# A change to a kernel

A Trainium2 kernel in Tile for eight cores. Each change is traced through the code before it is run; then its result is given, and at the end why.

## The inputs

From the reference program:

~~~python
D_MODEL = 2048
BATCH = 1
SEQ = 256
DEPTH = 1
N_META = 16
GRID_W = 64
C_HY = 1024
HY_ORDER = 2
HY_EMB = 33
HY_HID = 64
SHORT_K = 3
C_FN = 1024
FN_GROUPS = 4
C_NA = 1024
NA_HEADS = 16
NA_HEAD_DIM = C_NA // NA_HEADS
NA_KH_MAX = 8
NA_KW = 16
NA_QB = 16
NA_KU = 32
N_BRANCH = 3
EPS = 1e-6
NEG_INF = -1e30
SPLIT_SIZES = ((HY_ORDER + 1) * C_HY, C_HY, C_FN, C_FN, 3 * C_NA, C_NA, N_BRANCH * D_MODEL)
N_IN = sum(SPLIT_SIZES)
kernel_name = 'hybrid_hyena_fnet_natten_encoder'
_drawn_inputs = setup_float32
def setup_float32(seed: int = 0) -> dict:
    key = jax.random.key(0)
    ks = jax.random.split(key, 24)
    def nrm(k, shape, std):
        return std * jax.random.normal(k, shape, jnp.float32)
    L = SEQ + N_META
    decay0 = jnp.linspace(math.log(1e-2) / 1.5, math.log(1e-2) / 0.3, C_HY, dtype=jnp.float32)
    return {
        'x': nrm(ks[0], (BATCH, SEQ, D_MODEL), 1.0),
        'meta_tokens': nrm(ks[1], (N_META, D_MODEL), 1.0),
        'norm_g': 1.0 + nrm(ks[2], (DEPTH, D_MODEL), 0.02),
        'w_in': nrm(ks[3], (DEPTH, D_MODEL, N_IN), D_MODEL ** -0.5),
        'hy_conv_w': nrm(ks[4], (DEPTH, SHORT_K, (HY_ORDER + 1) * C_HY), SHORT_K ** -0.5),
        'hy_conv_b': nrm(ks[5], (DEPTH, (HY_ORDER + 1) * C_HY), 0.02),
        'hy_flt_w1': nrm(ks[6], (DEPTH, HY_EMB, HY_HID), HY_EMB ** -0.5),
        'hy_flt_b1': nrm(ks[7], (DEPTH, HY_HID), 0.1),
        'hy_flt_w2': nrm(ks[8], (DEPTH, HY_HID, HY_HID), HY_HID ** -0.5),
        'hy_flt_b2': nrm(ks[9], (DEPTH, HY_HID), 0.1),
        'hy_flt_w3': nrm(ks[10], (DEPTH, HY_HID, HY_HID), HY_HID ** -0.5),
        'hy_flt_b3': nrm(ks[11], (DEPTH, HY_HID), 0.1),
        'hy_flt_w4': nrm(ks[12], (DEPTH, HY_HID, HY_ORDER * 2 * C_HY), 0.5 * L ** -0.5),
        'hy_flt_freq': 1.0 + nrm(ks[13], (DEPTH, HY_HID), 0.1),
        'hy_decay': jnp.broadcast_to(decay0, (DEPTH, HY_ORDER, 2, C_HY)) + nrm(ks[14], (DEPTH, HY_ORDER, 2, C_HY), 0.1),
        'hy_skip': nrm(ks[15], (DEPTH, HY_ORDER, C_HY), 0.5),
        'na_rpb': nrm(ks[16], (DEPTH, NA_HEADS, 2 * NA_KH_MAX - 1, 2 * NA_KW - 1), 0.1),
        'na_meta_bias': nrm(ks[17], (DEPTH, NA_HEADS, N_META), 0.1),
        'w_branch_a': nrm(ks[18], (DEPTH, C_HY, D_MODEL), C_HY ** -0.5),
        'w_branch_b': nrm(ks[19], (DEPTH, C_FN, D_MODEL), C_FN ** -0.5),
        'w_branch_c': nrm(ks[20], (DEPTH, C_NA, D_MODEL), C_NA ** -0.5),
        'w_out': nrm(ks[21], (DEPTH, D_MODEL, D_MODEL), D_MODEL ** -0.5),
        'final_g': 1.0 + nrm(ks[22], (D_MODEL,), 0.02),
    }
def setup_float32(seed=0):
    import zlib
    import numpy as np
    out = dict(_drawn_inputs(seed))
    spreads = {}
    factors = {'norm_g': 4.802,
     'hy_conv_b': 3.776,
     'na_rpb': 50.936,
     'na_meta_bias': 173.157,
     'final_g': 22.656}
    for name, (base, spread) in spreads.items():
        noise = np.random.default_rng([zlib.crc32(name.encode()), seed]).standard_normal(out[name].shape)
        drawn = base * np.exp(spread * noise) if base else spread * noise
        out[name] = jnp.asarray(drawn.astype(out[name].dtype))
    for name, factor in factors.items():
        out[name] = (out[name] * factor).astype(out[name].dtype)
    return out
def setup_inputs():
    return {k: jnp.asarray(v).astype(jnp.bfloat16) for k, v in setup_float32(0).items()}
~~~

## The kernel

This version passes the check below. Parts that the changes do not touch are left out, as marked.

~~~python
import math
import ml_dtypes
import numpy as np
from concourse import bass, mybir
from concourse.replica_groups import get_cc_xor_peer_info
BF = mybir.dt.bfloat16
F32 = mybir.dt.float32
ACT = mybir.ActivationFunctionType
ALU = mybir.AluOpType
AX = mybir.AxisListType
L = 272
NM = 16
P = 128
ALL = ("core_a", "core_b", "hbm")
def input_shard_spec():
    return {
        "hy_decay": (None, None, None, ALL),
        "hy_skip": (None, None, ALL),
        "na_rpb": (None, ALL, None, None),
        "na_meta_bias": (None, ALL, None),
        "w_branch_a": (None, None, ALL),
        "w_branch_b": (None, None, ALL),
        "w_branch_c": (None, None, ALL),
        "w_out": (None, None, ALL),
        "final_g": (ALL,),
    }
def _bf(a):
    return np.ascontiguousarray(a.astype(np.float32).astype(ml_dtypes.bfloat16))
def _constants():
# ... lines 30 to 60 left out
    def main(m):
        n = m.shape[2]
        return _bf(m[:256].reshape(2, 128, 2, n).transpose(1, 0, 2, 3).reshape(128, 4, n))
    def main2(m):
        return _bf(m[:256].reshape(2, 128, -1).transpose(1, 0, 2))
    def block(parts, rows):
        out = np.zeros((rows, parts[0][1].shape[1]))
        for at, m in parts:
            out[at:at + m.shape[0]] = m
        return _bf(out)
# ... lines 71 to 78 left out
    early = np.concatenate([np.concatenate([negt, np.zeros((128, 1), f32)], 1).view(ml_dtypes.bfloat16),
                            _bf(np.eye(128)), _bf(mask), _bf(flip)], axis=1)
    feat = _bf(fpad)
    return dict(three, chm=_bf(chm), early=np.ascontiguousarray(early).view(f32), feat=feat)
def kernel(tc, ins, outs):
    nc = tc.nc
    C = {k: nc.inline_tensor(v, name="cst_" + k) for k, v in _constants().items()}
    pid = nc.sync.partition_id()
    pidp = nc.gpsimd.partition_id()
    out = outs[0]
    win = ins["w_in"].rearrange("o (k p) n -> p (o k) n", p=128)
    groups = [list(range(8))]
    E = mybir.EngineType
    with (
        tc.sbuf_pool(name="sb", bufs=1) as sb,
        tc.sbuf_pool(name="wk", bufs=2) as wk,
        tc.psum_pool(name="pz", bufs=3) as pz,
        tc.psum_pool(name="pt", bufs=2) as pt,
        tc.psum_pool(name="pm", bufs=3) as pm,
        tc.manual_schedule(engines={E.SP, E.Pool, E.PE}),
    ):
        def T(shape, name, dt=BF, tag=None):
            return sb.tile(list(shape), dt, name=name, tag=tag or name)
        mm = nc.tensor.matmul
        x2 = T((128, 2, 2048), "xtok")
        nc.sync.dma_start(out=x2[:, 0, :], in_=ins["x"][0, 0:128, :])
        early = T((128, 164), "early", F32)
        nc.scalar.dma_start(out=early[:], in_=C["early"][:, :])
        gx = T((128, 128), "gx")
        nc.vector.memset(gx[:], 0.0)
        nc.scalar.dma_start(out=gx[0:16, :], in_=bass.AP(ins["norm_g"], 0, [[128, 16], [1, 128]]))
        nc.scalar.dma_start(out=x2[:, 1, :], in_=ins["x"][0, 128:256, :])
        negt = early[:, 0:3]
        ident = early[:].bitcast(BF)[:, 8:136]
        mask = early[:].bitcast(BF)[:, 136:200]
        flip = early[:].bitcast(BF)[:, 200:328]
        feat = T((128, L), "feat")
        feats = feat[0:33, :]
        zt = T((128, 256), "zt")
        nc.vector.memset(zt[:], 0.0)
        xm = T((128, 2048), "xm")
        nc.vector.memset(xm[:], 0.0)
        sm = T((128, 128), "sm")
        nc.vector.memset(sm[:], 0.0)
        wz = {}
        def loadw(key, col, n):
            if key not in wz:
                wz[key] = T((128, 16, n), "wz_" + key, tag="xtok" if key == "mb" else None)
            nc.sync.dma_start(out=wz[key][:], in_=win[:, :, bass.ds(col, n)])
        wz["ma"] = T((128, 16, 256), "wz_ma")
        for a, b in ((0, 4), (4, 8), (8, 16)):
            nc.sync.dma_start(out=wz["ma"][:, a:b, :], in_=win[:, a:b, bass.ds(pid * 256 + 10240, 256)])
        nc.sync.dma_start(out=feat[:], in_=C["feat"][:, :])
        nc.sync.dma_start(out=xm[0:16, :], in_=ins["meta_tokens"][:, :])
        loadw("mc", pid * 256 + 10240 + 4096, 256)
        w2 = T((64, 64), "w2")
        nc.sync.dma_start(out=w2[:], in_=ins["hy_flt_w2"][0, :, :])
        w3 = T((64, 64), "w3")
        nc.sync.dma_start(out=w3[:], in_=ins["hy_flt_w3"][0, :, :])
        loadw("u", pid * 128, 128)
        xT = T((128, 16, L), "xT")
        xTs = T((128, 16, L), "xTs")
        ys = {b: T((128, 256), "ys_" + b) for b in "abc"}
        yg = {b: T((128, 8, 256), "yg_" + b) for b in "abc"}
        ms = [[T((128, 128), "ms%d%d" % (m, t)) for t in range(2)] for m in range(2)]
        mg = [[T((128, 8, 128), "mg%d%d" % (m, t)) for t in range(2)] for m in range(2)]
        fT = [T((128, 384), "fT%d" % i) for i in range(2)]
# ... lines 146 to 149 left out
        with tc.collective(replica_groups=groups, shared_outs=recvs, sems=12) as cc:
            def gather(dst, src, i):
                inc = cc.remote_dma_broadcast_einops(dst, src, remote_sem=cc.sems[i], repeat="R p f -> S p R f")
                cc.wait_inc(cc.sems[i], inc, acquire=[dst])
            w1 = T((33, 64), "w1")
            nc.gpsimd.dma_start(out=w1[:], in_=ins["hy_flt_w1"][0, :, :])
            for i, n in enumerate(("hy_flt_b1", "hy_flt_b2", "hy_flt_b3", "hy_flt_freq")):
                nc.gpsimd.dma_start(out=sm[i:1 + i, 0:64], in_=ins[n][:, :])
            fwd = T((128, 3, 896), "fwd")
            inv = T((128, 2, 2, 384), "inv")
            invr = T((128, 384), "invr")
            seqm = T((128, 2, 2, 256), "seqm")
            seqr = T((128, 256), "seqr")
            Ar = T((128, 128), "Ar")
            mhalf = T((128, 2), "mhalf", F32)
            nc.vector.memset(mhalf[:], -0.5)
            ones = T((128, 128), "ones")
            nc.vector.memset(ones[:], 1.0)
            ssq = T((128, 5), "ssq", F32)
            nc.vector.memset(ssq[:], 1.0)
            sin0 = T((128, 1), "sin0")
            nc.scalar.activation(sin0[:], mhalf[:, 0:1], ACT.Sin)
            pwarm = pt.tile([128, 256], F32, name="pwarm", tag="tp")
            def warm(n):
                for _ in range(n):
                    mm(pwarm[:], zt[:, 0:128], zt[:], start=True, stop=True)
            junk = xTs[:].rearrange("p k t -> p (k t)")
            msq = T((128, 3), "msq", F32)
            rst = T((128, 3), "rst", F32)
            rB = T((128, L), "rB")
            gT = T((128, 16), "gT", F32)
            with tc.manual_schedule(engines={E.DVE, E.Activation}):
                warm(15)
                pgx = pt.tile([128, 128], BF, name="pgx", tag="tp")
                nc.scalar.activation(junk[:, 1024:2048], x2[:, 0, 1024:2048], ACT.Square, accum_out=ssq[:, 1:2])
                for t in range(2):
                    for h in range(2):
                        p = pm.tile([128, 8, 128], BF, name="ptx", tag="mx")
                        for i in range(8):
                            nc.tensor.transpose(p[:, i, :], x2[:, t, (8 * h + i) * 128:(8 * h + i + 1) * 128], ident)
                            if (t, h, i) == (0, 0, 3):
                                nc.tensor.transpose(pgx[:], gx[:], ident)
                                nc.vector.tensor_copy(gT[:], pgx[:, 0:16])
                        lo = 16 + 128 * t
                        if h == 0:
                            for q in range(0, 8, 8 - 4 * t):
                                e = q + 8 - 4 * t
                                nc.vector.tensor_tensor(
                                    xT[:, q:e, lo:lo + 128], p[:, q:e, :],
                                    gT[:, q:e].unsqueeze(2).broadcast_to([128, e - q, 128]), ALU.mult)
                        else:
                            for i in range(8):
                                nc.scalar.activation(xT[:, 8 + i, lo:lo + 128], p[:, i, :], ACT.Copy, scale=gT[:, 8 + i:9 + i])
                nc.vector.scalar_tensor_tensor(
                    junk[:, 0:1024], x2[:, 0, 0:1024], 1.0, x2[:, 0, 0:1024], ALU.mult, ALU.mult, accum_out=ssq[:, 0:1])
                nc.vector.scalar_tensor_tensor(
                    junk[:, 2048:3328], x2[:, 1, 0:1280], 1.0, x2[:, 1, 0:1280], ALU.mult, ALU.mult, accum_out=ssq[:, 2:3])
                nc.scalar.activation(junk[:, 3328:4096], x2[:, 1, 1280:2048], ACT.Square, accum_out=ssq[:, 3:4])
                MAGIC = 12582912.0
                sins = []
                us_ = {}
                def sine_in(i, w, h_in):
                    ph = pm.tile([64, L], F32, name="ph", tag="mx")
                    mm(ph[:], w[:], h_in, start=True, stop=True)
                    u_ = T((64, L), "mlp_u%d" % i, F32, tag="mlp_u")
                    nc.scalar.activation(u_[:], ph[:], ACT.Identity, bias=fqb[:, i:1 + i], scale=fq[:])
                    us_[i] = u_
                def sine_mod(i):
                    u_ = us_[i]
                    r_ = T((64, L), "mlp_r%d" % i, F32, tag="mlp_r")
                    nc.vector.tensor_scalar(r_[:], u_[:], MAGIC, MAGIC, ALU.add, ALU.subtract)
                    nc.vector.tensor_tensor(u_[:], u_[:], r_[:], ALU.subtract)
                def sine_out(i, h_out):
                    sins.append(nc.scalar.activation(h_out, us_[i][:], ACT.Sin, scale=6.2831845))
                hh = [wk.tile([64, L], BF, name="mlp_h") for _ in range(2)]
                xres = T((128, 2, 256), "xres")
                nc.gpsimd.tensor_copy(xres[:], x2[:, :, bass.ds(pidp * 256, 256)])
                nc.gpsimd.memset(fwd[:, 0:2, 560:896], 0.0)
                nc.gpsimd.memset(fwd[:, 2, :], 0.0)
                h3 = T((64, 384), "h3")
                nc.gpsimd.memset(h3[:, 272:384], 0.0)
                nc.gpsimd.memset(inv[:, :, :, 272:384], 0.0)
                nc.gpsimd.memset(invr[:, 272:384], 0.0)
                nc.gpsimd.memset(seqr[:], 0.0)
                nc.gpsimd.memset(Ar[:], 0.0)
                pads = {}
                for n in ("upad", "x1pad", "vT"):
                    pads[n] = T((128, 384), n)
                    nc.gpsimd.memset(pads[n][:, 272:384], 0.0)
                qz = T((128, 2, 256), "qz")
                nc.gpsimd.memset(qz[:], 0.0)
                Vz = T((128, 2, 3, 128), "Vz")
                nc.gpsimd.memset(Vz[:], 0.0)
                pes = T((128, 4, 384), "pes")
                nc.gpsimd.memset(pes[:, :, 272:384], 0.0)
                for i in range(2):
                    nc.gpsimd.memset(fT[i][:, 272 + 32 * i:384], 0.0)
                cv = T((12, 128), "cv")
                nc.sync.dma_start(
                    out=cv[0:9, :],
                    in_=ins["hy_conv_w"].rearrange("o t (b c) -> (o t b) c", c=1024)[:, bass.ds(pid * 128, 128)])
                nc.sync.dma_start(
                    out=cv[9:12, :],
                    in_=ins["hy_conv_b"].rearrange("o (b c) -> (o b) c", c=1024)[:, bass.ds(pid * 128, 128)])
                loadw("x1", pid * 128 + 1024, 128)
                w4 = T((64, 4, 128), "w4")
                nc.sync.dma_start(
                    out=w4[:],
                    in_=ins["hy_flt_w4"].rearrange("o h (q c) -> (o h) q c", c=1024)[:, :, bass.ds(pid * 128, 128)])
                dec = T((128, 512), "dec")
                nc.sync.dma_start(
                    out=dec[:], in_=ins["hy_decay"].rearrange("a o d c -> a (o d c)")[0, :].partition_broadcast(128))
                skip = T((1, 256), "skip")
                nc.sync.dma_start(out=skip[:], in_=ins["hy_skip"].rearrange("a o c -> a (o c)"))
                loadw("fn", pid * 128 + 4096, 128)
                nc.sync.dma_start(out=fwd[:, 0:2, 0:560], in_=C["fwd"][:, :, :])
                nc.sync.dma_start(out=fwd[0:16, 2, 0:560], in_=C["fwd_t"][:, :])
                loadw("x2", pid * 128 + 2048, 128)
                nc.sync.dma_start(out=inv[:, :, :, 0:L].rearrange("p k c j -> p (k c) j"), in_=C["inv"][:, :, :])
                nc.sync.dma_start(out=invr[:, 0:L], in_=C["inv_r"][:, :])
                loadw("hg", pid * 128 + 3072, 128)
                loadw("q", pid * 128 + 6144, 128)
                loadw("k", pid * 128 + 7168, 128)
                rpt = T((128, 2, 256), "rpt")
                for h in range(2):
                    for lo in range(2):
                        nc.sync.dma_start(
                            out=rpt[64 * lo:64 * lo + 64, h, :],
                            in_=bass.AP(ins["na_rpb"], h * 465 + (5 - lo) * 31 - 48, [[1, 64], [1, 256]]))
                mbt = T((128, 2, 16), "mbt")
                nc.sync.dma_start(
                    out=mbt[:].rearrange("p h m -> p (h m)"),
                    in_=ins["na_meta_bias"].rearrange("a h m -> a (h m)")[0, :].partition_broadcast(128))
                loadw("v", pid * 128 + 8192, 128)
                loadw("ng", pid * 128 + 9216, 128)
                nc.sync.dma_start(out=seqm[:].rearrange("p k c j -> p (k c) j"), in_=C["seqm"][:, :, :])
                nc.sync.dma_start(out=seqr[0:64, :], in_=C["seqm_r"][:, :])
                chm = T((128, 2, 256), "chm")
                nc.sync.dma_start(out=chm[:], in_=C["chm"].rearrange("h (k p) n -> h p k n", p=128)[bass.ds(pid % 2, 1), :, :, :].rearrange("h p k n -> (h p) k n"))
                loadw("fg", pid * 128 + 5120, 128)
                loadw("mb", pid * 256 + 10240 + 2048, 256)
                wac = T((128, 16, 256), "wb_ac", tag="xT")
                wb = {"a": wac[:, 0:8], "c": wac[:, 8:16], "b": T((128, 8, 256), "wb_b", tag="xm")}
                for b in "acb":
                    nc.sync.dma_start(out=wb[b][:, :, :], in_=ins["w_branch_" + b].rearrange("o (k p) n -> p (o k) n", p=128))
                def zhalf(p, key, c0, lo, h, src=xTs):
                    for i in range(8 * h, 8 * h + 8):
                        mm(p[:, lo:L], wz[key][:, i, c0:c0 + 128], src[:, i, lo:L], start=(i == 0), stop=(i == 15))
                def zproj(key, c0=0, lo=0, between=None):
                    p = pz.tile([128, L], F32, name="pzt", tag="z")
                    zhalf(p, key, c0, lo, 0)
                    if between:
                        between()
                    zhalf(p, key, c0, lo, 1)
                    return p
                tg = {}
                def gate(p, b, m):
                    t = T((128, 256), "tg_%s%d" % (b, m))
                    nc.scalar.activation(t[:], p[:, 16:L], ACT.Tanh, scale=0.5)
                    tg[b, m] = t
                def merge_gate(b, m, between=None):
                    gate(zproj("m" + b, m * 128, 16, between), b, m)
                def short_conv(p, b, o, lo):
                    cw = lambda t: cvT[:, 3 * t + b:1 + 3 * t + b]
                    acc = wk.tile([128, L], F32, name="cacc")
                    nc.scalar.activation(acc[:, lo:L], p[:, lo:L], ACT.Identity, bias=cvT[:, 9 + b:10 + b], scale=cw(1))
                    a = max(lo, 1)
                    nc.vector.scalar_tensor_tensor(acc[:, a:L], p[:, a - 1:L - 1], cw(0), acc[:, a:L], ALU.mult, ALU.add)
                    nc.vector.scalar_tensor_tensor(o[:, lo:L - 1], p[:, lo + 1:L], cw(2), acc[:, lo:L - 1], ALU.mult, ALU.add)
                    nc.vector.tensor_copy(o[:, L - 1:L], acc[:, L - 1:L])
                def gate2(p, name):
                    th = wk.tile([128, 256], F32, name="gth")
                    nc.scalar.activation(th[:], p[:, 16:L], ACT.Tanh, scale=0.5)
                    g = T((128, 256), name)
                    nc.vector.scalar_tensor_tensor(g[:], th[:], 1.0, p[:, 16:L], ALU.add, ALU.mult)
                    return g
                def to_tok(src, name):
                    p = pt.tile([128, 3, 128], BF, name="ptt", tag="tp")
                    for k in range(3):
                        nc.tensor.transpose(p[:, k, :], src[:, k * 128:(k + 1) * 128], ident)
                    t = T((128, 3, 128), name)
                    nc.scalar.activation(t[:], p[:], ACT.Copy)
                    return t
                def spectrum(v, o):
                    V = wk.tile([128, 2, 384], BF, name="Vs")
                    for c, cols in ((0, (0, 128, 512)), (1, (256, 384))):
                        pv = pm.tile([128, 3, 128], F32, name="pv", tag="mx")
# ... lines 337 to 339 left out
                        n = 128 * len(cols)
                        nc.scalar.activation(V[:, c, 0:n], pv[:].rearrange("p a b -> p (a b)")[:, 0:n], ACT.Copy)
                    t1 = wk.tile([128, 2, 256], BF, name="sp1")
                    t2 = wk.tile([128, 2, 256], BF, name="sp2")
                    kr = Kf[:, 0, o, :, :].rearrange("p a b -> p (a b)").unsqueeze(1).broadcast_to([128, 2, 256])
                    ki = Kf[:, 1, o, :, :].rearrange("p a b -> p (a b)").unsqueeze(1).broadcast_to([128, 2, 256])
                    nc.vector.tensor_tensor(t1[:], V[:, :, 0:256], kr, ALU.mult)
                    nc.vector.tensor_tensor(t2[:], V[:, :, 0:256], ki, ALU.mult)
                    R = wk.tile([128, 5, 128], BF, name="spR")
                    Rf = R[:].rearrange("p a b -> p (a b)")
                    nc.vector.tensor_tensor(Rf[:, 0:256], t1[:, 0, :], t2[:, 1, :], ALU.add)
                    nc.vector.tensor_tensor(Rf[:, 256:512], t1[:, 1, :], t2[:, 0, :], ALU.subtract)
                    nc.vector.tensor_tensor(Rf[:, 512:640], V[:, 0, 256:384], Kr[:, o, :], ALU.mult)
                    return R
                pe_ = {}
                zs = {}
                def early_gate(b, m, h):
                    if h == 0:
                        pe_[b, m] = pz.tile([128, L], F32, name="pzt", tag="z")
                    zhalf(pe_[b, m], "m" + b, m * 128, 16, h, xT)
                def rescale(b, m):
                    zs[b, m] = T((128, 256), "zs_%s%d" % (b, m))
                    nc.vector.tensor_tensor(zs[b, m][:], pe_[b, m][:, 16:L], rB[:, 16:L], ALU.mult)
                early_gate("a", 0, 0)
                early_gate("a", 1, 0)
                pmt = pt.tile([128, 16, 16], BF, name="pmt", tag="tp")
                for i in range(16):
                    nc.tensor.transpose(pmt[:, i, :], xm[0:16, i * 128:(i + 1) * 128], ident[0:16, 0:16])
                nc.scalar.activation(junk[:, 0:2048], xm[:], ACT.Square, accum_out=ssq[:, 4:5])
                early_gate("a", 0, 1)
                nc.vector.tensor_tensor(ssq[:, 0:4:2], ssq[:, 0:4:2], ssq[:, 1:4:2], ALU.add)
                nc.vector.tensor_scalar(msq[:, 0:2], ssq[:, 0:4:2], 1.0 / 2048.0, 1e-6, ALU.mult, ALU.add)
                nc.gpsimd.tensor_tensor(rst[:, 0:2], msq[:, 0:2], mhalf[:], ALU.pow)
                nc.vector.tensor_tensor(
                    xT[:, :, 0:16], pmt[:], gT[:].unsqueeze(2).broadcast_to([128, 16, 16]), ALU.mult)
                early_gate("a", 1, 1)
                psm = pt.tile([128, 128], BF, name="psm", tag="tp")
                nc.tensor.transpose(psm[:], sm[:], ident)
                fb = T((64, 4), "fb", F32)
                nc.vector.tensor_copy(fb[:], psm[0:64, 0:4])
                fq = T((64, 1), "fq", F32)
                nc.vector.tensor_scalar(fq[:], fb[:, 3:4], 1.0 / (2.0 * math.pi), None, ALU.mult)
                fqb = T((64, 3), "fqb", F32)
                nc.vector.tensor_scalar(fqb[:], fb[:, 0:3], fq[:], None, ALU.mult)
                nc.vector.tensor_scalar(msq[:, 2:3], ssq[:, 4:5], 1.0 / 2048.0, 1e-6, ALU.mult, ALU.add)
                nc.gpsimd.tensor_tensor(rst[:, 2:3], msq[:, 2:3], mhalf[:, 0:1], ALU.pow)
                dg = T((128, 2, 128), "dg")
                nc.vector.tensor_tensor(
                    dg[:], ident.unsqueeze(1).broadcast_to([128, 2, 128]),
                    rst[:, 0:2].unsqueeze(2).broadcast_to([128, 2, 128]), ALU.mult)
                dm = T((128, 16), "dm")
                nc.vector.tensor_scalar(dm[:], ident[:, 0:16], rst[:, 2:3], None, ALU.mult)
                sine_in(0, w1, feats)
                sine_mod(0)
                early_gate("c", 0, 0)
                pB = pt.tile([128, L], F32, name="pB", tag="tp")
                mm(pB[:, 16:L], ones[:], dg[:].rearrange("p t c -> p (t c)"), start=True, stop=True)
                mm(pB[:, 0:16], ones[:], dm[:], start=True, stop=True)
                nc.scalar.activation(rB[:], pB[:], ACT.Copy)
                sine_out(0, hh[0][:])
                early_gate("c", 0, 1)
                rescale("a", 0)
                rescale("a", 1)
                def scale_tokens(c):
                    nc.vector.tensor_tensor(
                        xTs[:, 4 * c:4 * c + 4, :], xT[:, 4 * c:4 * c + 4, :],
                        rB[:].unsqueeze(1).broadcast_to([128, 4, L]), ALU.mult)
                sine_in(1, w2, hh[0][:])
                scale_tokens(0)
                sine_mod(1)
                sine_out(1, hh[1][:])
                early_gate("c", 1, 0)
                for c in range(1, 4):
                    scale_tokens(c)
                early_gate("c", 1, 1)
                pcv = pt.tile([128, 12], BF, name="pcv", tag="tp")
                nc.tensor.transpose(pcv[:], cv[:], ident[0:12, 0:12])
                sine_in(2, w3, hh[1][:])
                sine_mod(2)
                sine_out(2, h3[:, 0:L])
                rescale("c", 0)
                rescale("c", 1)
                cvT = T((128, 12), "cvT", F32)
                nc.vector.tensor_copy(cvT[:], pcv[:])
                ad = T((128, 512), "ad", F32)
                nc.vector.scalar_tensor_tensor(ad[:], dec[:], -1.0, dec[:], ALU.mult, ALU.max)
            kk = T((128, 3, 4, 128), "kk")
            ksum = T((128, 3, 2, 128), "ksum")
            kdif = T((128, 3, 2, 128), "kdif")
            def filters():
                for k in range(3):
                    pk = pm.tile([128, 512], F32, name="pk", tag="mx")
                    mm(pk[:], h3[:, k * 128:(k + 1) * 128], w4[:].rearrange("h q c -> h (q c)"), start=True, stop=True)
                    ex = wk.tile([128, 512], F32, name="ex")
                    nc.scalar.activation(ex[:], ad[:], ACT.Exp, scale=negt[:, k:k + 1])
                    nc.vector.tensor_tensor(kk[:, k, :, :].rearrange("p q c -> p (q c)"), pk[:], ex[:], ALU.mult)
                nc.vector.tensor_copy(
                    kk[0:1, 0, :, :].rearrange("p (o d) c -> p o d c", d=2)[:, :, 1, :],
                    skip[:].rearrange("p (o c) -> p o c", o=2))
            def filter_parts(dst, a, b, op):
                for k in range(3):
                    kv = kk[:, k, :, :].rearrange("p (o d) c -> p o d c", d=2)
                    nc.vector.tensor_tensor(dst[:, k, :, :], kv[:, :, a, :], kv[:, :, b, :], op)
            upad, x1pad, vT = pads["upad"], pads["x1pad"], pads["vT"]
            with tc.manual_schedule(engines={E.DVE, E.Activation}):
                pu = zproj("u")
                px1 = zproj("x1", between=filters)
                short_conv(pu, 0, upad, 0)
                filter_parts(ksum, 0, 1, ALU.add)
                filter_parts(kdif, 1, 0, ALU.subtract)
                short_conv(px1, 1, x1pad, 0)
                for b in "ac":
                    for m in range(2):
                        t = T((128, 256), "tg_%s%d" % (b, m))
                        nc.scalar.activation(t[:], zs[b, m][:], ACT.Tanh, scale=0.5)
                        tg[b, m] = t
                for dst, src in ((576, 512), (608, 544), (640, 512), (736, 512), (800, 544)):
                    nc.gpsimd.tensor_copy(fwd[:, :, dst:dst + 16], fwd[:, :, src:src + 16])
                nc.gpsimd.tensor_scalar(fwd[:, :, 832:848], fwd[:, :, 544:560], -1.0, None, ALU.mult)
                pf = zproj("fn")
                nc.scalar.activation(fT[0][:, 0:L], pf[:], ACT.Copy)
                nc.scalar.activation(fT[0][:, 288:304], pf[:, 256:L], ACT.Copy)
            for arm in tc.SwitchCoreId([E.Pool], n=128):
                peer = get_cc_xor_peer_info(arm.logical % 128, 1)
                cc.remote_dma(fT[1][:, 0:304], fT[0][:, 0:304], remote_sem=cc.sems[11], pid=peer.peer_pid,
                              routing_id=peer.peer_routing_id, dma_engine_mask=peer.peer_dma_mask)
            cc.wait_inc(cc.sems[11], 16, acquire=[fT[1][:, 0:304]])
            uT = to_tok(upad, "uT")
            Kf = T((128, 2, 2, 2, 128), "Kf")
            for m in range(2):
                pK = pm.tile([128, 2, 256], F32, name="pK", tag="mx")
                for c in range(2):
                    src = ksum if c == 0 else kdif
                    for k in range(3):
                        mm(pK[:, c, :], fwd[:, k, c * 256 + m * 128:c * 256 + (m + 1) * 128],
                           src[:, k, :, :].rearrange("p o c -> p (o c)"), start=(k == 0), stop=(k == 2))
                nc.scalar.activation(Kf[:, 0, :, m, :], pK[:, 0, :].rearrange("p (o c) -> p o c", o=2), ACT.Copy)
                nc.vector.tensor_copy(Kf[:, 1, :, m, :], pK[:, 1, :].rearrange("p (o c) -> p o c", o=2))
            Kr = T((128, 2, 128), "Kr")
            pK = pm.tile([128, 256], F32, name="pKr", tag="mx")
            for i in range(6):
                k, c = i // 2, i % 2
                mm(pK[:], fwd[:, k, 640 + 128 * c:768 + 128 * c],
                   (ksum if c == 0 else kdif)[:, k, :, :].rearrange("p o c -> p (o c)"), start=(i == 0), stop=(i == 5))
            nc.scalar.activation(Kr[:].rearrange("p o c -> p (o c)"), pK[:], ACT.Copy)
            R1 = spectrum(uT, 0)
            px2 = zproj("x2")
            x2 = T((128, L), "x2c")
            short_conv(px2, 2, x2, 16)
            x1T = to_tok(x1pad, "x1T")
            pc = pm.tile([128, 3, 128], F32, name="pc", tag="mx")
            for m in range(3):
                for i in range(5):
                    lhs = inv[:, i % 2, i // 2, m * 128:(m + 1) * 128] if i < 4 else invr[:, m * 128:(m + 1) * 128]
                    mm(pc[:, m, :], lhs, R1[:, i, :], start=(i == 0), stop=(i == 4))
            z2 = T((128, 3, 128), "z2")
# ... lines 496 to 498 left out
            xga = T((128, 256), "xga")
            nc.vector.scalar_tensor_tensor(xga[:], sg[:], 0.25, x2[:, 16:L], ALU.mult, ALU.mult)
            R2 = spectrum(z2, 1)
            pq = zproj("q", 0, 16)
            nc.scalar.activation(qz[0:64, 0, :], pq[0:64, 16:L], ACT.Copy, scale=0.125)
            nc.vector.tensor_scalar(qz[64:128, 1, :], pq[64:128, 16:L], 0.125, None, ALU.mult)
            pk_ = zproj("k")
            kT = T((128, L), "kT")
            nc.vector.tensor_copy(kT[:], pk_[:])
            pya = pm.tile([128, 256], F32, name="pya", tag="mx")
            for i in range(5):
                rhs = inv[:, i % 2, i // 2, 16:272] if i < 4 else invr[:, 16:272]
                mm(pya[:], R2[:, i, :], rhs, start=(i == 0), stop=(i == 4))
            nc.vector.tensor_tensor(ys["a"][:], pya[:], xga[:], ALU.mult)
            gather(yg["a"][:], ys["a"][:], 0)
            rp = T((128, 2, 6, 64), "rp")
            for h in range(2):
                win6 = rpt[:, h, 0:64].unsqueeze(1).broadcast_to([128, 6, 64])
                win6 = bass.AP(win6.tensor, win6.offset, [win6.ap[0], [31, 6], [1, 64]])
                nc.vector.tensor_tensor(rp[:, h], win6, mask.unsqueeze(1).broadcast_to([128, 6, 64]), ALU.add)
            pv_ = zproj("v")
            nc.scalar.activation(vT[:, 0:L], pv_[:], ACT.Copy)
            def scores(h, t):
                ps = pm.tile([128, L], F32, name="ps", tag="mx")
                mm(ps[:], qz[:, h, t * 128:(t + 1) * 128], kT[:], start=True, stop=False)
                mm(ps[:, 16:L], flip, rp[:, h, 2 - 2 * t:6 - 2 * t, :].rearrange("p j c -> p (j c)"), start=False, stop=False)
                mm(ps[:, 0:16], ident, mbt[:, h, :], start=False, stop=True)
                nmx = wk.tile([128, 1], F32, name="nmx")
                nc.vector.tensor_reduce(nmx[:], ps[:], axis=AX.X, op=ALU.max, negate=True)
                pe = pes[:, 2 * h + t, 0:L]
                sme = wk.tile([128, 1], F32, name="sme")
                nc.scalar.activation(pe, ps[:], ACT.Exp, bias=nmx[:], accum_out=sme[:])
                rs = wk.tile([128, 1], F32, name="rs")
                nc.vector.reciprocal(rs[:], sme[:])
                nc.vector.tensor_scalar(pe, pe, rs[:], None, ALU.mult)
            PT = T((128, 2, 3, 256), "PT")
            def probs(h):
                ptp = pt.tile([128, 3, 256], BF, name="ptp", tag="tp")
                for t in range(2):
                    for k in range(3):
                        nc.tensor.transpose(ptp[:, k, t * 128:(t + 1) * 128], pes[:, 2 * h + t, k * 128:(k + 1) * 128], ident)
                if h == 0:
                    nc.scalar.activation(PT[:, h, :, :], ptp[:], ACT.Copy)
                else:
                    nc.vector.tensor_copy(PT[:, h, :, :], ptp[:])
# ... lines 544 to 547 left out
            ptv = pt.tile([128, 3, 128], BF, name="ptv", tag="tp")
# ... lines 549 to 552 left out
            def attend():
                po = pm.tile([128, 256], F32, name="po", tag="mx")
                for i in range(6):
                    h, k = i // 3, i % 3
                    mm(po[:], Vz[:, h, k, :], PT[:, h, k, :], start=(i == 0), stop=(i == 5))
                nc.vector.scalar_tensor_tensor(ys["c"][:], po[:], 0.25, sgc[:], ALU.mult, ALU.mult)
                gather(yg["c"][:], ys["c"][:], 1)
# ... lines 560 to 562 left out
            A = T((128, 2, 256), "A")
            for k in range(3):
                pa = pm.tile([128, 256], F32, name="pa", tag="mx")
# ... lines 566 to 572 left out
            def seq_dft():
                pyb = pm.tile([128, 256], F32, name="pyb", tag="mx")
                for i in range(4):
                    k, c = i // 2, i % 2
                    mm(pyb[:], A[:, k, c * 128:(c + 1) * 128], seqm[:, k, c, :], start=(i == 0), stop=False)
                mm(pyb[:], Ar[:], seqr[:], start=False, stop=True)
                nc.vector.tensor_tensor(ys["b"][:], pyb[:], sgb[:], ALU.mult)
                gather(yg["b"][:], ys["b"][:], 2)
# ... lines 581 to 584 left out
            def load_out(m, a, b):
                nc.sync.dma_start(out=wo[:, 8 * m + a:8 * m + b, :], in_=wout[m, :, a:b, :])
# ... lines 587 to 590 left out
            def branch(b, m, t0, n):
                p = pm.tile([128, n], F32, name="pb", tag="mx")
                for r in range(8):
                    mm(p[:], wb[b][:, r, m * 128:(m + 1) * 128], yg[b][:, r, t0:t0 + n], start=(r == 0), stop=(r == 7))
                t = wk.tile([128, 256], F32, name="mt_" + b, tag={"a": "cacc", "c": "gth", "b": "sp1"}[b])[:, 0:n]
# ... lines 596 to 622 left out
            with tc.manual_schedule(engines={E.DVE, E.Activation}):
                def project(t, cols):
                    ps_ = [pm.tile([128, 128], F32, name="pout", tag="mx") for _ in cols]
# ... lines 626 to 632 left out
                    for po_, c in zip(ps_, cols):
                        h = hs[t][c]
                        jk = wk.tile([128, 128], BF, name="jk")
# ... lines 636 to 646 left out
                def rms(t):
                    tot = T((128, 1), "tot%d" % t, F32)
                    jt = T((128, 16), "jt%d" % t, F32)
                    nc.vector.scalar_tensor_tensor(
                        jt[:], hg[t][:].rearrange("p a r c -> p (a r) c")[:, :, 64], 1.0 / 2048.0,
                        eps[:].broadcast_to([128, 16]), ALU.mult, ALU.add, accum_out=tot[:])
                    fr_ = T((128, 1), "frs%d" % t, F32)
                    nc.vector.reciprocal(tot[:], tot[:])
                    nc.scalar.activation(fr_[:], tot[:], ACT.Sqrt)
                    return fr_
                def scale(eng, t, r0, r1, fr_):
                    src, dst = hb[t][:, :, r0:r1, 0:128].rearrange("p a r c -> p r a c"), oo[t][:, r0:r1]
                    if eng == "v":
                        nc.vector.tensor_scalar(dst, src, fr_[:], None, ALU.mult)
                    else:
                        nc.scalar.activation(dst, src, ACT.Copy, scale=fr_[:])
                def store(eng, t, r0, r1):
                    eng.dma_start(out=out[0, t * 128:(t + 1) * 128, r0 * 256:r1 * 256],
                                  in_=oo[t][:, r0:r1].rearrange("p r a c -> p (r a c)"))
# ... lines 666 to 680 left out
~~~

## The check

Each version is built for the chip and then run in the instruction-level simulator with its race detector on. The run must end, and the outputs must be finite and agree with the reference within bounds. A version can fail by a data race, a semaphore race, a deadlock, NaN or inf, wrong values, a read of memory that it has not written, or a refusal by the build. The simulator fills memory that was never written with NaN and refuses most reads of bytes that still belong to an earlier tile. Tile gives a tile its slot at its first write; tiles of one tag take their slots in the order in which the code first writes them, while other ready work may be reordered; a deadlock over slots is found when the kernel is built.

## Change 1, to the kernel above

~~~diff
--- before.py
+++ after.py
@@ -128,9 +128,14 @@
         wz["ma"] = T((128, 16, 256), "wz_ma")
         for a, b in ((0, 4), (4, 8), (8, 16)):
             nc.sync.dma_start(out=wz["ma"][:, a:b, :], in_=win[:, a:b, bass.ds(pid * 256 + 10240, 256)])
-        nc.sync.dma_start(out=feat[:], in_=C["feat"][:, :])
         nc.sync.dma_start(out=xm[0:16, :], in_=ins["meta_tokens"][:, :])
-        loadw("mc", pid * 256 + 10240 + 4096, 256)
+        wz["mc"] = T((128, 16, 256), "wz_mc")
+        for h in range(2):
+            nc.sync.dma_start(
+                out=wz["mc"][:, 8 * h:8 * h + 8, :],
+                in_=win[:, 8 * h:8 * h + 8, bass.ds(pid * 256 + 10240 + 4096, 256)])
+            if h == 0:
+                nc.sync.dma_start(out=feat[:], in_=C["feat"][:, :])
         w2 = T((64, 64), "w2")
         nc.sync.dma_start(out=w2[:], in_=ins["hy_flt_w2"][0, :, :])
         w3 = T((64, 64), "w3")
@@ -165,7 +170,7 @@
             nc.vector.memset(mhalf[:], -0.5)
             ones = T((128, 128), "ones")
             nc.vector.memset(ones[:], 1.0)
-            ssq = T((128, 5), "ssq", F32)
+            ssq = T((128, 6), "ssq", F32)
             nc.vector.memset(ssq[:], 1.0)
             sin0 = T((128, 1), "sin0")
             nc.scalar.activation(sin0[:], mhalf[:, 0:1], ACT.Sin)
@@ -181,30 +186,29 @@
             with tc.manual_schedule(engines={E.DVE, E.Activation}):
                 warm(15)
                 pgx = pt.tile([128, 128], BF, name="pgx", tag="tp")
-                nc.scalar.activation(junk[:, 1024:2048], x2[:, 0, 1024:2048], ACT.Square, accum_out=ssq[:, 1:2])
+                nc.tensor.transpose(pgx[:], gx[:], ident)
+                nc.scalar.activation(junk[:, 2048:3072], x2[:, 0, 1024:2048], ACT.Square, accum_out=ssq[:, 1:2])
+                nc.vector.tensor_copy(gT[:], pgx[:, 0:16])
                 for t in range(2):
-                    for h in range(2):
-                        p = pm.tile([128, 8, 128], BF, name="ptx", tag="mx")
-                        for i in range(8):
-                            nc.tensor.transpose(p[:, i, :], x2[:, t, (8 * h + i) * 128:(8 * h + i + 1) * 128], ident)
-                            if (t, h, i) == (0, 0, 3):
-                                nc.tensor.transpose(pgx[:], gx[:], ident)
-                                nc.vector.tensor_copy(gT[:], pgx[:, 0:16])
-                        lo = 16 + 128 * t
-                        if h == 0:
-                            for q in range(0, 8, 8 - 4 * t):
-                                e = q + 8 - 4 * t
-                                nc.vector.tensor_tensor(
-                                    xT[:, q:e, lo:lo + 128], p[:, q:e, :],
-                                    gT[:, q:e].unsqueeze(2).broadcast_to([128, e - q, 128]), ALU.mult)
+                    lo = 16 + 128 * t
+                    for q in range(0, 16, 4):
+                        pool, tag = {(0, 12): (pz, "z"), (1, 0): (pt, "tp")}.get((t, q), (pm, "mx"))
+                        p = pool.tile([128, 4, 128], BF, name="ptx", tag=tag)
+                        for i in range(4):
+                            nc.tensor.transpose(p[:, i, :], x2[:, t, (q + i) * 128:(q + i + 1) * 128], ident)
+                        if q < 8 or (t, q) == (1, 8):
+                            nc.vector.tensor_tensor(
+                                xT[:, q:q + 4, lo:lo + 128], p[:],
+                                gT[:, q:q + 4].unsqueeze(2).broadcast_to([128, 4, 128]), ALU.mult)
                         else:
-                            for i in range(8):
-                                nc.scalar.activation(xT[:, 8 + i, lo:lo + 128], p[:, i, :], ACT.Copy, scale=gT[:, 8 + i:9 + i])
-                nc.vector.scalar_tensor_tensor(
-                    junk[:, 0:1024], x2[:, 0, 0:1024], 1.0, x2[:, 0, 0:1024], ALU.mult, ALU.mult, accum_out=ssq[:, 0:1])
-                nc.vector.scalar_tensor_tensor(
-                    junk[:, 2048:3328], x2[:, 1, 0:1280], 1.0, x2[:, 1, 0:1280], ALU.mult, ALU.mult, accum_out=ssq[:, 2:3])
-                nc.scalar.activation(junk[:, 3328:4096], x2[:, 1, 1280:2048], ACT.Square, accum_out=ssq[:, 3:4])
+                            for i in range(q, q + 4):
+                                nc.scalar.activation(xT[:, i, lo:lo + 128], p[:, i - q, :], ACT.Copy, scale=gT[:, i:i + 1])
+                for t in range(2):
+                    nc.vector.scalar_tensor_tensor(
+                        junk[:, 1024 * t:1024 * t + 1024], x2[:, t, 0:1024], 1.0, x2[:, t, 0:1024],
+                        ALU.mult, ALU.mult, accum_out=ssq[:, 2 * t:1 + 2 * t])
+                nc.scalar.activation(junk[:, 3072:4096], x2[:, 1, 1024:2048], ACT.Square, accum_out=ssq[:, 3:4])
+                nc.scalar.activation(junk[:, 2048:3584], xm[:, 512:2048], ACT.Square, accum_out=ssq[:, 5:6])
                 MAGIC = 12582912.0
                 sins = []
                 us_ = {}
@@ -292,9 +296,11 @@
                 wb = {"a": wac[:, 0:8], "c": wac[:, 8:16], "b": T((128, 8, 256), "wb_b", tag="xm")}
                 for b in "acb":
                     nc.sync.dma_start(out=wb[b][:, :, :], in_=ins["w_branch_" + b].rearrange("o (k p) n -> p (o k) n", p=128))
-                def zhalf(p, key, c0, lo, h, src=xTs):
-                    for i in range(8 * h, 8 * h + 8):
+                def zpart(p, key, c0, lo, a, b, src=xTs):
+                    for i in range(a, b):
                         mm(p[:, lo:L], wz[key][:, i, c0:c0 + 128], src[:, i, lo:L], start=(i == 0), stop=(i == 15))
+                def zhalf(p, key, c0, lo, h):
+                    zpart(p, key, c0, lo, 8 * h, 8 * h + 8)
                 def zproj(key, c0=0, lo=0, between=None):
                     p = pz.tile([128, L], F32, name="pzt", tag="z")
                     zhalf(p, key, c0, lo, 0)
@@ -353,51 +359,56 @@
                     return R
                 pe_ = {}
                 zs = {}
-                def early_gate(b, m, h):
-                    if h == 0:
-                        pe_[b, m] = pz.tile([128, L], F32, name="pzt", tag="z")
-                    zhalf(pe_[b, m], "m" + b, m * 128, 16, h, xT)
+                def early_gate(b, m, lo, hi):
+                    if lo == 0:
+                        pe_[b, m] = (pm if (b, m) == ("c", 1) else pz).tile(
+                            [128, L], F32, name="pzt", tag="mx" if (b, m) == ("c", 1) else "z")
+                    zpart(pe_[b, m], "m" + b, m * 128, 16, lo, hi, xT)
                 def rescale(b, m):
                     zs[b, m] = T((128, 256), "zs_%s%d" % (b, m))
                     nc.vector.tensor_tensor(zs[b, m][:], pe_[b, m][:, 16:L], rB[:, 16:L], ALU.mult)
-                early_gate("a", 0, 0)
-                early_gate("a", 1, 0)
+                for lo in (0, 4):
+                    for m in range(2):
+                        early_gate("a", m, lo, lo + 4)
+                early_gate("a", 0, 8, 16)
+                nc.vector.tensor_tensor(ssq[:, 0:4:2], ssq[:, 0:4:2], ssq[:, 1:4:2], ALU.add)
+                nc.vector.tensor_scalar(msq[:, 0:2], ssq[:, 0:4:2], 1.0 / 2048.0, 1e-6, ALU.mult, ALU.add)
+                nc.gpsimd.tensor_tensor(rst[:, 0:2], msq[:, 0:2], mhalf[:], ALU.pow)
+                nc.vector.scalar_tensor_tensor(
+                    junk[:, 0:512], xm[:, 0:512], 1.0, xm[:, 0:512], ALU.mult, ALU.mult, accum_out=ssq[:, 4:5])
                 pmt = pt.tile([128, 16, 16], BF, name="pmt", tag="tp")
                 for i in range(16):
                     nc.tensor.transpose(pmt[:, i, :], xm[0:16, i * 128:(i + 1) * 128], ident[0:16, 0:16])
-                nc.scalar.activation(junk[:, 0:2048], xm[:], ACT.Square, accum_out=ssq[:, 4:5])
-                early_gate("a", 0, 1)
-                nc.vector.tensor_tensor(ssq[:, 0:4:2], ssq[:, 0:4:2], ssq[:, 1:4:2], ALU.add)
-                nc.vector.tensor_scalar(msq[:, 0:2], ssq[:, 0:4:2], 1.0 / 2048.0, 1e-6, ALU.mult, ALU.add)
-                nc.gpsimd.tensor_tensor(rst[:, 0:2], msq[:, 0:2], mhalf[:], ALU.pow)
-                nc.vector.tensor_tensor(
-                    xT[:, :, 0:16], pmt[:], gT[:].unsqueeze(2).broadcast_to([128, 16, 16]), ALU.mult)
-                early_gate("a", 1, 1)
                 psm = pt.tile([128, 128], BF, name="psm", tag="tp")
                 nc.tensor.transpose(psm[:], sm[:], ident)
+                early_gate("a", 1, 8, 16)
+                nc.vector.tensor_tensor(ssq[:, 4:5], ssq[:, 4:5], ssq[:, 5:6], ALU.add)
+                nc.vector.tensor_scalar(msq[:, 2:3], ssq[:, 4:5], 1.0 / 2048.0, 1e-6, ALU.mult, ALU.add)
+                nc.gpsimd.tensor_tensor(rst[:, 2:3], msq[:, 2:3], mhalf[:, 0:1], ALU.pow)
                 fb = T((64, 4), "fb", F32)
                 nc.vector.tensor_copy(fb[:], psm[0:64, 0:4])
                 fq = T((64, 1), "fq", F32)
                 nc.vector.tensor_scalar(fq[:], fb[:, 3:4], 1.0 / (2.0 * math.pi), None, ALU.mult)
                 fqb = T((64, 3), "fqb", F32)
                 nc.vector.tensor_scalar(fqb[:], fb[:, 0:3], fq[:], None, ALU.mult)
-                nc.vector.tensor_scalar(msq[:, 2:3], ssq[:, 4:5], 1.0 / 2048.0, 1e-6, ALU.mult, ALU.add)
-                nc.gpsimd.tensor_tensor(rst[:, 2:3], msq[:, 2:3], mhalf[:, 0:1], ALU.pow)
+                nc.vector.tensor_tensor(
+                    xT[:, :, 0:16], pmt[:], gT[:].unsqueeze(2).broadcast_to([128, 16, 16]), ALU.mult)
                 dg = T((128, 2, 128), "dg")
                 nc.vector.tensor_tensor(
                     dg[:], ident.unsqueeze(1).broadcast_to([128, 2, 128]),
                     rst[:, 0:2].unsqueeze(2).broadcast_to([128, 2, 128]), ALU.mult)
                 dm = T((128, 16), "dm")
                 nc.vector.tensor_scalar(dm[:], ident[:, 0:16], rst[:, 2:3], None, ALU.mult)
+                early_gate("c", 0, 0, 8)
                 sine_in(0, w1, feats)
                 sine_mod(0)
-                early_gate("c", 0, 0)
+                early_gate("c", 1, 0, 8)
                 pB = pt.tile([128, L], F32, name="pB", tag="tp")
                 mm(pB[:, 16:L], ones[:], dg[:].rearrange("p t c -> p (t c)"), start=True, stop=True)
                 mm(pB[:, 0:16], ones[:], dm[:], start=True, stop=True)
                 nc.scalar.activation(rB[:], pB[:], ACT.Copy)
                 sine_out(0, hh[0][:])
-                early_gate("c", 0, 1)
+                early_gate("c", 0, 8, 16)
                 rescale("a", 0)
                 rescale("a", 1)
                 def scale_tokens(c):
@@ -408,10 +419,9 @@
                 scale_tokens(0)
                 sine_mod(1)
                 sine_out(1, hh[1][:])
-                early_gate("c", 1, 0)
                 for c in range(1, 4):
                     scale_tokens(c)
-                early_gate("c", 1, 1)
+                early_gate("c", 1, 8, 16)
                 pcv = pt.tile([128, 12], BF, name="pcv", tag="tp")
                 nc.tensor.transpose(pcv[:], cv[:], ident[0:12, 0:12])
                 sine_in(2, w3, hh[1][:])
~~~

### Trace

1. Hunks in order.
 - Loads: `feat` moves from before `xm` to between two half loads of `wz["mc"]`, which is now a tile `T((128, 16, 256), "wz_mc")` made directly.
 - `ssq` grows from 5 to 6 fp32 columns.
 - Front end: the `pgx` transpose and `gT` copy move ahead of the loop. The eight-chunk `ptx` tiles become four-chunk tiles in pools `pm`, `pz` and `pt`. The squares are split anew, and one over `xm[:, 512:2048]` into `ssq[:, 5:6]` is added.
 - `zhalf` becomes a wrapper over `zpart(a, b)` and loses its `src` argument.
 - Gates: `early_gate` takes a chunk range, and the ("c", 1) tile moves to `pm`/"mx". The `pmt`, `psm`, `ssq` and `rst` work is reordered.
 - The ("c", 1) gate's first half moves earlier.

2. Are all bytes of `mc` and `feat` written before use? For h=0 chunks 0:8 are written, then `feat`, and for h=1 chunks 8:16. The column start `pid * 256 + 10240 + 4096` and width 256 are the old ones. `feat` is still loaded whole, ahead of `sine_in(0, w1, feats)` in code order. `loadw("mc", ...)` was the only printed loader, and the dictionary entry is set directly. Readers on other engines get Tile's waits on these writes.

3. Do the new sums of squares cover each element once? For x2 row block 0, the vector engine takes 0:1024 into column 0 and ACT takes 1024:2048 into column 1. For block 1, the vector engine takes 0:1024 into `ssq[:, 2:3]` and ACT takes 1024:2048 into column 3. The add over `0:4:2` and `1:4:2` pairs 0 with 1 and 2 with 3. For `xm`, 0:512 goes to column 4, 512:2048 to column 5, and `ssq[:, 4:5] + ssq[:, 5:6]` joins them before `msq[:, 2:3]`. The totals are 2048 elements each.

4. Do the junk writes collide? `junk` is xTs with 16*272 = 4352 columns. ACT writes 2048:3072, 3072:4096 and 2048:3584; the vector engine writes 0:1024, 1024:2048 and 0:512. The two engines' ranges are disjoint. Later `scale_tokens(c)` on the vector engine overwrites ACT's junk from c=1 up (columns 1088:2176 onward), a write-after-write on the tracked tile xTs, so a wait is generated.

5. The front-end loop by hand. For t=0: q=0, 4, 8 take "mx" slots 0, 1, 2, and q=12 takes "z" slot 0. For t=1: q=0 takes "tp", and q=4, 8, 12 take "mx" again. Each tile is 4*128*2 = 1024 bytes, inside one 2 KiB bank.
 Readers: the vector engine has (0,0), (0,4), (1,0), (1,4), (1,8); ACT has (0,8), (0,12), (1,12). Each tile has one reader engine, and the reads of all 16 chunks at both t cover xT columns 16:272. The ACT index `p[:, i - q, :]` runs 0..3. `gT` is copied from `pgx` before any of them.

6. Can slot waits in that loop form a cycle? PE at (1,4) needs (0,0) read by the vector engine; (1,8) needs (0,4), vector; (1,12) needs (0,8), ACT. The vector engine's order is gT, (0,0), (0,4), (1,0), (1,4), (1,8), and ACT's is the first Square, (0,8), (0,12), (1,12). Each waits only on earlier work. The (1,0) tile needs `pwarm` or `pgx` free. `pwarm`'s only printed use is `warm(15)`, and `pgx` is read by the gT copy, so it proceeds.

7. The "tp" sequence is now pwarm, pgx, ptx(1,0), pmt, psm, pB, pcv over two slots. The delicate point: psm is written before pmt is read, since the vector order is fb (psm), fq, fqb, then `xT[:, :, 0:16]` (pmt). This needs both slots at once. pmt takes pgx's slot, freed by the gT copy, and psm takes ptx(1,0)'s slot, freed by the vector multiply long before. On the printed uses `pwarm` holds nothing by then, so both coexist. A later `warm` call in left-out code would change this; none is printed. pB then needs psm or pmt released: both reads precede dg and dm on the vector engine, and pB itself waits for dg and dm anyway. pcv then needs the other slot, already read.

8. The "z" sequence: ptx(0,12) slot 0, a0 slot 1, a1 slot 2, c0 slot 0. c0 needs the ACT copies of (0,12), which depend only on gT and PE. The next is `zproj("u")`, which needs `rescale("a", 0)` on the vector engine; that needs rB from ACT and pB from PE, all earlier. No cycle appears.

9. The "mx" sequence continues with ph0, c1, ph1, ph2, pk. In turn order: ph0 takes slot 0 (after (1,4)), c1 slot 1 (after (1,8)), ph1 slot 2 (after (1,12)), ph2 slot 0 (after ACT's Identity on ph0). The pk in slot 1 needs `rescale("c", 1)`, which precedes `filters` on the vector queue. Does c1's long hold block ph1 or ph2? Two slots remain, and each ph is freed by one ACT Identity.

10. Engine orders over the MLP. PE: c0 chunks 0..7, ph0, c1 0..7, pB, c0 8..15, ph1, c1 8..15, pcv, ph2. ACT: Identity 0, rB, Sin 0, Identity 1, Sin 1, Identity 2, Sin 2. Vector: sine_mod 0, rescale a0 and a1, scale 0, sine_mod 1, scale 1..3, sine_mod 2, rescale c0 and c1. Identity 0 needs fqb, computed before dg. ph1 needs Sin 0, which needs sine_mod 0, which needs Identity 0. Every edge points backward in code order.

11. Are the accumulation groups whole? a0 gets chunks 0:4, 4:8, 8:16; a1 the same; c0 and c1 get 0:8 and 8:16. `start=(i == 0)` and `stop=(i == 15)` occur once each, and the tile is made when `lo == 0`. Interleaved groups sit in separate banks; the Trainium skill's page "PSUM — Partial Sum Buffer" says a first matmul clears bits over its own bank and quadrants only, so no group disturbs another. Any stale bits are cleared by that start.

12. Do the gates read xT before it is written? They read `src[:, i, lo:L]` with lo=16, while the meta columns 0:16 are written later and read only by `scale_tokens`, behind the pmt multiply. `zproj` still calls `zhalf` with five arguments, and the default src is xTs.

13. Pool order: `rst[:, 0:2]` then `rst[:, 2:3]`, each after its msq write; Pool touches no PSUM. Empty xm rows give msq = 1e-6 and a power near 1000, multiplied by zeros of ident below row 16, so dm stays finite.

14. Slot reuse outside PSUM: "xm" passes to wb_b after the square reads and pmt transposes, and "xT" to wac after scale_tokens and the c gates. None of these readers waits on a later SP load.

15. No fault was found. The riskiest new access is the psm transpose while pmt is still unread, closed by `nc.vector.tensor_copy(gT[:], pgx[:, 0:16])` and the (1,0) multiply, which free two "tp" slots beforehand. The residual doubt is an unseen later use of `pwarm`. The forecast is a pass.

Verdict before the run: it passes the check (chance of passing: 80 in 100).

### Result

The version passed the check.

## Why change 1 passed

A near version deadlocked:

~~~text
concourse.bass_interp.DeadlockException: Deadlock detected!
Tile pzt_441 (needed by I-442, InstMatmult from kernel.py::301) is waiting for a slot of tag 'z' of pool 'pz' (bufs=3); all of that tag's slots are held by pzt_354, pzt_359, pzt_425.
Tile wb_ac_349 (needed by I-351, InstDMACopy from kernel.py::298) is waiting for a slot of tag 'xT' of pool 'sb' (bufs=1); all of that tag's slots are held by xT_145.
If the tiles on a line above must be live at the same time, raise bufs= for their tag or give some of them another tag.
Core 0, ins I-352, InstDMACopy from kernel.py::298 deadlocked waiting for instruction I-351, InstDMACopy from kernel.py::298 to start in instruction I-352
[cut]
~~~

From that version to this one:

~~~diff
--- before.py
+++ after.py
@@ -362,5 +362,6 @@
                 def early_gate(b, m, lo, hi):
                     if lo == 0:
-                        pe_[b, m] = pz.tile([128, L], F32, name="pzt", tag="z")
+                        pe_[b, m] = (pm if (b, m) == ("c", 1) else pz).tile(
+                            [128, L], F32, name="pzt", tag="mx" if (b, m) == ("c", 1) else "z")
                     zpart(pe_[b, m], "m" + b, m * 128, 16, lo, hi, xT)
                 def rescale(b, m):
~~~

The place that could most easily break is where the second `c` gate gets its bank. `early_gate("c", 1, 0, 8)` now stands before `pB` in PE's manual order, while a0, a1 and c0 are all still open. The two `a` gates are released only by `rescale("a", 0)` and `rescale("a", 1)`, which read `rB`; `rB` is copied from `pB`, whose matmuls come after the first half of the c1 gate on PE. c0 is read later still, by `rescale("c", 0)`.

The line that keeps it right is `pe_[b, m] = (pm if (b, m) == ("c", 1) else pz).tile(`. In `pm`, c1 gets one of three "mx" slots, each freed by reads of the front-end `ptx` tiles, none of which needs `pB`.

The near version kept c1 in "z" with `bufs=3`. Its message shows `pzt_441`, needed by matmult I-442, waiting while `pzt_354`, `pzt_359` and `pzt_425` hold all three slots: counted along the code, these numbers are c1 behind a0, a1 and c0. PE stops there, `pB` never runs, so no rescale frees a slot. The wait of `wb_ac_349` for `xT_145` likely follows, since the unfinished gates still read `xT`. The rule, from the code's order and the message: a tile cannot take a slot whose release depends on a later instruction of the same in-order engine.

On a chip. No chip run of this version is shown, and a pass in the simulator leaves that open.

The trace in hindsight. The forecast was right. Steps 8, 9 and 10 decide it: three gates in "z", c1 in "mx", and a PE order with c1's first half before `pB`. Together they give an acyclic order.

The trace did not say why c1 had to leave "z". It asked only whether c1 would block the `ph` tiles, and step 15 named the `psm` transpose as the riskiest access. The near run shows that the pool choice was the sharper risk.

The pass settles the doubt in steps 7 and 15 about `pwarm`: unseen code does not upset the slots. Step 7 rested on left-out lines there.

To carry over. When a change opens one more PSUM accumulation before the matmul whose result releases the earlier ones, count the tiles of that tag still open at that point in PE's order. If they reach `bufs`, check that some slot's release does not depend on a later PE instruction.
